# A change to a kernel

A Trainium2 kernel in raw Bass. Each change is traced through the code before it is run; then its result is given, and at the end why.

## The inputs

From the reference program:

~~~python
D_MODEL = 1024
BATCH = 1
SEQ = 256
DEPTH = 1
CTX_LEN = 256
GRID_W = 64
POOL_WINDOWS = (2, 4, 8, 16)
POOL_GROUPS = len(POOL_WINDOWS)
POOL_GROUP_DIM = 128
POOL_WIDTH = POOL_GROUPS * POOL_GROUP_DIM
GLA_HEADS = 4
GLA_DK = D_MODEL // 2
GLA_DV = D_MODEL
GLA_HK = GLA_DK // GLA_HEADS
GLA_HV = GLA_DV // GLA_HEADS
GLA_GATE_RANK = 16
GLA_GATE_NORMALIZER = 16.0
GLA_CHUNK = 64
N_BRANCHES = 2
IN_WIDTHS = (POOL_WIDTH, GLA_DK, GLA_DK, GLA_DV, GLA_DV, N_BRANCHES * D_MODEL, 2 * GLA_GATE_RANK)
IN_SPLITS = tuple(int(s) for s in np.cumsum(IN_WIDTHS)[:-1])
D_IN = int(sum(IN_WIDTHS))
N_GROUPS = 4
EXPERTS_PER_GROUP = 8
N_EXPERTS = N_GROUPS * EXPERTS_PER_GROUP
TOP_K_IN_GROUP = 2
D_EXPERT = D_MODEL // 2
MOD_CHUNKS = 6
EPS = 1e-6
DEPTH_2 = 2
CHUNK = 64
RMS_EPS = 1e-6
DN_WIDTH = D_MODEL // 2
DN_DHEAD = 128
DN_HEADS = DN_WIDTH // DN_DHEAD
DN_CONV = 4
SA_WIDTH = D_MODEL // 4
SA_DHEAD = 64
SA_HEADS = SA_WIDTH // SA_DHEAD
SA_DKV = SA_DHEAD
IDX_HEADS = 4
def setup_inputs(seed=0):
    out = dict(first_inputs(seed))
    for name, value in second_inputs(seed + 1).items():
        if name != "x":
            out[name + "_2"] = value
    return out
def setup_inputs(seed=0):
    import zlib
    import numpy as np
    out = dict(_drawn_inputs(seed))
    spreads = {}
    factors = {'router_grp_b': 8.0,
     'router_exp_b': 4.342,
     'hg_lb_2': 8.0,
     'hg_norm_2': 10.397,
     'gla_onorm_g': 2.914,
     'dn_norm_2': 5.892,
     'g_ffn_post_2': 3.044}
    for name, (base, spread) in spreads.items():
        noise = np.random.default_rng([zlib.crc32(name.encode()), seed]).standard_normal(out[name].shape)
        drawn = base * np.exp(spread * noise) if base else spread * noise
        out[name] = jnp.asarray(drawn.astype(out[name].dtype))
    for name, factor in factors.items():
        out[name] = (out[name] * factor).astype(out[name].dtype)
    return out
~~~

## The kernel

This version passes the check below. Parts that the changes do not touch are left out, as marked.

~~~python
from contextlib import ExitStack
import numpy as np
import concourse.bass as bass
from concourse import mybir
ALU = mybir.AluOpType
ACT = mybir.ActivationFunctionType
F32 = mybir.dt.float32
I32 = mybir.dt.int32
AX = mybir.AxisListType
P = 128
D = 1024
T = 256
KT = D // P
TT = T // P
# ... lines 15 to 24 left out
GH = 4
# ... lines 26 to 29 left out
N_EXP = 32
D_EXP = 512
SLOTS = 64
FEW = 32
FIXED, LARGE = 8, 8
# ... lines 35 to 53 left out
PER_LAYER = {
# ... lines 55 to 59 left out
    "gated": 11, "gelu_ready": 11, "gx_ready": 2, "h_ready3": 32, "hg_args": 1, "hg_exp": 3, "kdec_ready": 1,
    "kvb_ready": 6, "oa_ready": 1, "mixer_squares": 2, "oam_ready": 2, "oc_ready": 1,
    "p_arg": 2, "p_exp": 2, "part_sums": 16, "p_ready": 2, "qdec2_ready": 1, "qdec_ready": 1, "qk_levels": 2,
    "qk_normed": 2, "relu_used": 4, "rs_ready": 8, "sq_f": 12, "sq_x2": 8, "summed": 4,
    "x_new": 8, "zt_ready": 1,
# ... lines 65 to 72 stand in the diff
    same = (r // CH) == (c // CH)
    parts = {
        "ident": r == c,
        "ones": np.ones((P, P)),
        "eps": np.full((P, 1), EPS),
        "eps_squared": np.full((P, 1), EPS * EPS),
        "one": np.ones((P, 1)),
# ... lines 80 to 130 left out
def build(nc, W, out):
    offs, _ = constants()
    ctx = ExitStack()
    with ctx:
# ... lines 135 to 142 left out
        def C(name):
            a, n = offs[name]
            return cst[:, a:a + n]
# ... lines 146 to 170 left out
        PS = ctx.enter_context(nc.psum_tensor("PS", [P, 8, 512], F32))
# ... lines 172 to 179 left out
        wl = [sem(f"slab_in{i}") for i in range(3)]
# ... lines 181 to 186 left out
        psum_full = sem("psum_full")
        psum_free = [sem(f"psum_free{b}") for b in range(8)]
        bank_uses = [0] * 8
        units_done = [0]
        def S(name):
            return sem(name)
        class Phase:
            def __init__(self, banks):
                self.banks, self.at, self.layer = banks, {}, 0
            def bank(self, pe, key):
                b = self.banks[len(self.at) % len(self.banks)]
                if bank_uses[b]:
                    pe.wait_ge(psum_free[b], bank_uses[b])
                bank_uses[b] += 1
                units_done[0] += 1
                self.at[(self.layer, key)] = (units_done[0], b, bank_uses[b])
                return b
            def hold(self, pe, key):
                b = self.banks[len(self.at) % len(self.banks)]
                if bank_uses[b]:
                    pe.wait_ge(psum_free[b], bank_uses[b])
                bank_uses[b] += 1
                self.at[(self.layer, key)] = (None, b, bank_uses[b])
                return b
            def read(self, eng, key):
                u, b, _ = self.at[(self.layer, key)]
                eng.wait_ge(psum_full, u)
                return b
            def place(self, key):
                return self.at[(self.layer, key)][1]
            def freed(self, eng, key):
                _, b, use = self.at[(self.layer, key)]
                eng.wait_ge(psum_free[b], use)
        ph1, ph2, ph3 = Phase(range(1, 8)), Phase(range(4, 8)), Phase([4, 5, 6, 7, 0, 1, 2, 3])
        def th(t):
            return slice(t * P, (t + 1) * P)
# ... lines 223 to 238 left out
        hboth = A1.take(KT, 2 * T)
        vtok = A1.take(4, GDV)
        kT = A1.take(GH, 2 * T)
# ... lines 242 to 290 left out
        thousands = lambda v: [v[:, i * 1024:(i + 1) * 1024].rearrange("p (k c) -> p k c", k=4) for i in range(v.shape[1] // 1024)]
        flat_qT, flat_vtok = qT.rearrange("p h t -> p (h t)"), vtok.rearrange("p a b -> p (a b)")
# ... lines 293 to 298 left out
        fives = lambda v: [v[:, i * 512:(i + 1) * 512].rearrange("p (k c) -> p k c", k=4) for i in range(v.shape[1] // 512)]
        first_sum = sb("first_sum", [P, 4, P])[:, :, :]
# ... lines 301 to 306 left out
        def seven_rows(name, k, t):
            if name == "gate":
                return hboth[:, 4 * k:4 * k + 4, T + t * P:T + (t + 1) * P]
# ... lines 310 to 313 left out
        def seven_products(key, n):
            return 14 + 7 * SEVEN.index(key) + n
        def seven_held(key, n):
            return 6 + 4 * SEVEN.index(key) + n
        def seven_sums(key, n):
            return 4 + 4 * SEVEN.index(key) + n
# ... lines 320 to 325 stand in the diff
        csil_kept = small[:, 8:16]
        otok_rstd = small[:, 0:8].rearrange("p (h t) -> p h t", h=GH)
        def mod(m, v, k):
            return mods[:, 8 * m + k, v:v + 1]
        A2 = Area(arena, ARENA)
        h2T = A2.take(KT, T)
        h2n = A2.take(KT, T)
        h2t = A2.take(TT, D)
# ... lines 334 to 337 left out
        ytok = A2.take(D)
        PT = A2.take(T)
        hid_few = hid.rearrange("p f s -> p (f s)")[:, 0:4 * SLOTS].rearrange("p (f s) -> p f s", f=4)
        sel = A2.take(TT, 2, SLOTS)
# ... lines 342 to 348 left out
        mx1 = A2.take(4)
# ... lines 350 to 355 left out
        m32 = [M2.take(TT, N_EXP) for _ in range(8)]
        ranks = M2.take(TT, N_EXP)
        weights = small[:, 0:TT * N_EXP].rearrange("p (t n) -> p t n", t=TT)
        part2 = hidt.rearrange("p (t i c) -> p t i c", t=TT, i=2)
# ... lines 360 to 363 left out
        ranks_at = M3.take(TT, N_EXP)
# ... lines 365 to 502 left out
        SL1 = [("k", 0, cols(win, K0)), ("v", 0, cols(win, V0)), ("v", 1, cols(win, V0 + 512)),
# ... lines 504 to 510 left out
        for n, after in enumerate((("u", 0), ("gate", 0), ("gate", 1), ("gate", 3))):
# ... lines 512 to 514 left out
        where1 = {(n, j): i for i, (n, j, _) in enumerate(SL1)}
# ... lines 516 to 538 left out
        before1 = (0, 64, 64)
# ... lines 540 to 542 left out
        last_unit1 = {}
# ... lines 544 to 548 left out
        for name, a, b_ in (("bi", BQI0, BKI0), ("aq", AQ0, AK0), ("ak", AK0, AV0), ("av", AV0, AZ0),
                            ("cqf", CQ0, CI0), ("cig", CI0, CI0 + 512), ("az", AZ0, AB0)):
# ... lines 551 to 567 left out
        def seven_quarter(key, v, k):
            return slot(where1[key])[:, 4 * k:4 * k + 4, T * v:T * (v + 1)]
        block = ctx.enter_context(nc.Block())
        @block.tensor
        def _(pe):
# ... lines 573 to 580 left out
            def slab(name, j, k=KT):
                i = where1[(name, j)]
                pe.wait_ge(wl[i % 3], before1[i % 3] + 16 * (i // 3 + 1))
                return slot(i, k)
# ... lines 585 to 601 left out
            def modulation(h, ns):
                for n in ns:
                    src, arrived, count = first_place(h, n)
                    pe.wait_ge(arrived, count)
                    for k in range(2):
                        for j in range(4):
                            last = mm(PS[32 * j:32 * (j + 1), 0, T * h:T * (h + 1)], csil[:, 2 * n + k, :],
                                      src[:, k, j // 2, (j % 2) * T:(j % 2 + 1) * T],
                                      start=(n == 0 and k == 0), stop=(n == FIRST_PIECES - 1 and k == 1),
                                      skip_group_check=True)
# ... lines 612 to 639 left out
            def when_ready(counts, view):
                seen = set()
                def rows(k):
                    if k not in seen:
                        seen.add(k)
                        for name, n in counts(k):
                            pe.wait_ge(S(name), n)
                    return view(k)
                return rows
# ... lines 649 to 656 left out
            def seven_project(name, j):
# ... lines 658 to 676 left out
                w4, b4 = summed(2), tokens(2)
# ... lines 678 to 681 left out
                w4, b4 = summed(3), tokens(3)
                pe.wait_ge(S("held_copied"), seven_held(key, 2))
                product(b_a, w4, b4)
                w4 = summed(4)
                pe.wait_ge(S("held_copied"), seven_held(key, 3))
                product(b_d, w4, rows(1, 1), end=True)
                b4 = tokens(4)
# ... lines 689 to 752 left out
            pe.wait_ge(S("tokens_summed"), 4)
            v_product("vD", v_tokens[3], v_quarter(1, 1), end=True, waits=lambda t: pe.wait_ge(S("held_copied"), 3 + t), ts=range(1))
# ... lines 755 to 757 left out
            v_product("vD", v_tokens[3], v_quarter(1, 1), end=True, waits=lambda t: pe.wait_ge(S("held_copied"), 3 + t), ts=range(1, 2))
            ph1.freed(pe, "lr_sum")
            for d in range(2):
                banks = [ph1.bank(pe, ("z", d, h)) for h in range(GH)]
# ... lines 762 to 808 left out
            pe.wait_ge(S("fourth_read"), 2)
# ... lines 810 to 855 left out
            w = slab("pbr", 0, 4)
            for g in range(4):
                tiles(ph1, ("pbr", g), [(slice(i * T, (i + 1) * T), lambda k, f=2 * g + i: w[:, k, f * P:(f + 1) * P],
                                         lambda k: yp[:, k, :]) for i in range(2)], 4)
            last_unit1[where1[("pbr", 0)]] = ("pbr", 3)
            modulation_turned(2)
# ... lines 862 to 881 stand in the diff
                b = ph2.bank(pe, ("route", t))
                for k in range(KT):
                    pe.wait_ge(S("h2_ready"), KT * t + k + 1)
                    mm(PS[:, b, 0:36], h2T[:, k, th(t)], rw[:, k, :], start=(k == 0), stop=False)
                mm(PS[:, b, 0:36], C("ones")[0:1, :], rb[0:1, :], start=False, stop=True).then_inc(psum_full, 1)
            def h2_turned(t):
                for g in range(2):
                    b = ph2.bank(pe, ("h2t", t, g))
# ... lines 890 to 926 stand in the diff
            rounds = pe.value_load(rounds_i[0:1, 0:1])
            def gather(i):
                pe.wait_ge(S("sel_ready"), i)
                for f in range(KT):
                    for t in range(TT):
                        last = mm(PS[:, 6 + f // 4, (f % 4) * P:(f % 4 + 1) * P], h2t[:, t, f * P:(f + 1) * P],
                                  sel[:, t].rearrange("p e s -> p (e s)"), start=(t == 0), stop=(t == TT - 1))
                    if f % 4 == 3:
                        last.then_inc(S("gathered"), 1)
            def scatter(f):
                return mm(PS[:, f // 2, (f % 2) * T:(f % 2 + 1) * T], ytok[:, f * P:(f + 1) * P], PT,
                          start=False, stop=False, skip_group_check=True)
# ... lines 939 to 1121 left out
            for l in range(LAYERS):
# ... lines 1123 to 1373 left out
                def attended(j, tiles_):
                    w = slab3("out", j)
                    for i in tiles_:
                        for k in (4, 5):
                            mm(PS[:, b_out[j], th(i)], w[:, k, th(i)], cat[:, k, th(0)], start=(i == 0 and k == 4), stop=False,
                               skip_group_check=True)
# ... lines 1380 to 1482 left out
                def seven(j):
                    pe.wait_ge(S("held_copied"), held_due(j, 3))
                    product(ph3.place(("A", j)), summed(j, 3), tsum[:, 2])
                def five_and_six(j):
                    b = ph3.hold(pe, ("D", j))
                    w4 = summed(j, 1)
# ... lines 1489 to 1491 left out
                    w4 = summed(j, 2)
                    pe.wait_ge(S("held_copied"), held_due(j, 1))
                    product(ph3.place(("A", j)), w4, tsum[:, 1])
                def four(j):
                    pe.wait_ge(S("fourth_read"), due("fourth_read", j - FIRST_SUMMED + 1))
                    product(ph3.place(("A", j)), raw(j, 1, 1), tsum[:, 3], end=True)
                def three(j):
# ... lines 1499 to 1517 left out
                def down_product(name, s):
                    if s == 0:
                        ph3.hold(pe, ("down", name))
                    if name in ("one", "two"):
                        pe.wait_ge(S("gated"), due("gated", 2 * s + 2))
                        k = ("one", "two").index(name)
                        w4, b4 = down_quarter(s, 0, k), gated[:, 4 * s + 2 * k:4 * s + 2 * k + 2, th(0)]
                    elif name == "four":
                        w4, b4 = down_quarter(s, 1, 1), down_tokens(s, 4)
                    elif name == "three":
                        w4, b4 = down_summed(s, 4), gated[:, 4 * s + 2:4 * s + 4, th(1)]
                    else:
                        n = ("five", "six", "seven").index(name) + 1
                        w4, b4 = down_summed(s, n), down_tokens(s, n)
# ... lines 1532 to 1591 left out
        def _(sp):
# ... lines 1593 to 1603 left out
            def key_half(h):
                ks = slice(KT // 2 * h, KT // 2 * (h + 1))
                sp.dma_start(slot(0)[:, ks], SL1[0][2][:, ks]).then_inc(wl[0] if h else first_keys_in, 16)
# ... lines 1607 to 1615 left out
            for i, (name, j, src) in enumerate(SL1[1:], 1):
                if i < 3:
                    sp.wait_ge(S("mod_read"), 2 * i)
                else:
# ... lines 1620 to 1628 left out
                    if SL1[i - 3][0] == "v":
                        sp.wait_ge(S("sum_products"), 14 if SL1[i - 3][1] else 4)
                        sp.wait_ge(S("weights_summed"), 4)
                    elif SL1[i - 3][0:2] in SEVEN:
                        sp.wait_ge(S("sum_products"), seven_products(SL1[i - 3][0:2], 7))
                        sp.wait_ge(S("weights_summed"), seven_sums(SL1[i - 3][0:2], 4))
                    elif SL1[i - 3][0] == "mod":
                        sp.wait_ge(S("mod_rows"), KT + MOD_SLABS[SL1[i - 3][1]][-1] + 1)
                    else:
                        ph1.read(sp, last_unit1[i - 3])
                sp.dma_start(slot(i, src.shape[1]), src).then_inc(wl[i % 3], 16)
# ... lines 1640 to 1660 left out
            sp.wait_ge(S("mod_turned"), 4)
            fetch(5, *first[5])
            fetch_spare(0, second[0])
            sp.wait_ge(S("sum_products"), seven_products(("gbr", 1), 7))
# ... lines 1665 to 1671 stand in the diff
                if i == len(SL1) - 3:
                    sp.wait_ge(S("mixed_ready"), 4)
                    fetch_spare(1, second[1])
            def fetch_spare_w3(src):
# ... lines 1676 to 1754 left out
            for l in range(LAYERS):
                ph3.layer = l
                for i, (name, j, parts) in enumerate(SL3):
                    if l == 0 and i in (0, 2):
                        sp.wait_ge(w3_read if i else w1_read, visits)
                    if l or i >= 3:
# ... lines 1761 to 1764 left out
                        elif SL3[before][0] == "up":
                            n = SL3[before][1] - FIRST_SUMMED + 1
                            sp.wait_ge(S("sum_products"), products_due("four", SL3[before][1]))
                            sp.wait_ge(S("weights_summed"), due("weights_summed", 4 * n))
                        elif SL3[before][1] < DOWN_SUMMED:
                            sp.wait_ge(S("sum_products"), products_due("four", f"d{SL3[before][1]}"))
                            sp.wait_ge(S("weights_summed"),
# ... lines 1772 to 1788 left out
        def _(act):
# ... lines 1790 to 1922 left out
                    A(dst, pair_of_tiles(ph1.place((bank, key))), ACT.Copy).then_inc(S("held_copied"), 1)
# ... lines 1924 to 2012 left out
            for l in range(LAYERS):
# ... lines 2014 to 2064 left out
                for q_ in range(2):
                    act.wait_ge(S("conv_ready"), due("conv_ready", q_ + 1))
                    four = slice(4 * q_, 4 * q_ + 4)
# ... lines 2068 to 2167 left out
                two = lambda b: PS[:, b, 0:T].rearrange("p (i c) -> p i c", i=2)
# ... lines 2169 to 2176 left out
                for j in range(FIRST_SUMMED, FFT // 2 + 2):
# ... lines 2178 to 2181 left out
                    def hold(n, step, at):
                        act.wait_ge(S("sum_products"), products_due(step, j))
                        A(held[:, n, j % 2], two(ph3.place((at, j))), ACT.Copy).then_inc(S("held_copied"), 1)
# ... lines 2185 to 2226 left out
        def _(dve):
# ... lines 2228 to 2300 left out
                V.tensor_tensor(v_weights[n], a, b, op).then_inc(S("weights_summed"), 1)
# ... lines 2302 to 2317 left out
                V.tensor_tensor(v_tokens[n], a, b, op).then_inc(S("tokens_summed"), 1)
# ... lines 2319 to 2417 left out
            def seven_weight_sums(key, ns):
                i, to = where1[key], seven_weights[key]
                (a11, a12), (a21, a22) = [[seven_quarter(key, v, k) for k in range(2)] for v in range(2)]
                for n in ns:
                    if n == 1:
                        dve.wait_ge(wl[i % 3], before1[i % 3] + 16 * (i // 3 + 1))
                    elif n % 2 == 0:
                        dve.wait_ge(S("weights_summed"), seven_sums(key, n - 1))
                    a, b_, op = ((a21, a22, ALU.add), (to[0], a11, ALU.subtract), (a11, a21, ALU.subtract),
                                 (a12, to[1], ALU.subtract))[n - 1]
                    V.tensor_tensor(to[n - 1], a, b_, op).then_inc(S("weights_summed"), 1)
            def seven_tokens_summed(key, ns):
                name, to = key[0], seven_tokens[key[0]]
                for n in ns:
                    if n % 2 == 0:
                        dve.wait_ge(S("tokens_summed"), seven_token_sums(key, n - 1))
                    a, b_ = ((seven_rows(name, 0, 1), seven_rows(name, 0, 0)), (seven_rows(name, 1, 1), to[0]),
                             (seven_rows(name, 1, 1), seven_rows(name, 0, 1)), (seven_rows(name, 1, 0), to[1]))[n - 1]
                    V.tensor_tensor(to[n - 1], a, b_, ALU.subtract).then_inc(S("tokens_summed"), 1)
            def seven_added(key):
                for bank, v, t, held, product in (("B", 0, 0, 1, 2), (None, 1, 1, 4, 0), ("D", 0, 1, 2, 6)):
                    place = seven_place(key, v, t)
                    dve.wait_ge(S("held_copied"), seven_held(key, held))
                    if bank:
                        dve.wait_ge(S("sum_products"), seven_products(key, product))
# ... lines 2443 to 2446 left out
            for h in range(GH):
                if h >= 2:
                    ph1.read(dve, ("o", h - 2))
                banks = [ph1.read(dve, ("kv", h, n)) for n in range(4)]
# ... lines 2451 to 2458 left out
                update(0, 1).then_inc(psum_free[banks[1]], 1)
                update(1, 1).then_inc(psum_free[banks[0]], 1)
                for n in range(2):
                    ph1.freed(dve, ("kv", h, n))
                update(0, 2).then_inc(psum_free[banks[2]], 1)
                update(1, 2).then_inc(psum_free[banks[3]], 1)
# ... lines 2465 to 2508 left out
            V.tensor_tensor(pooled, pooled, hboth[:, 0:4, 0:T], ALU.subtract).then_inc(S("pooled_ready"), 1)
# ... lines 2510 to 2530 left out
            dve.wait_ge(S("sum_products"), seven_products(("gate", 3), 7))
# ... lines 2532 to 2534 left out
            for g in range(4):
                seven_weight_sums(("gbr", 0), (g + 1,))
                b = ph1.read(dve, ("pbr", g))
                V.tensor_tensor(mixed[:, 2 * g:2 * g + 2, :], PS[:, b, :].rearrange("p (j t) -> p j t", j=2),
# ... lines 2539 to 2545 stand in the diff
                if j == 0:
                    ph1.freed(dve, ("A", ("gate", 3)))
                ph1.freed(dve, ("D", unit))
                o = 4 * j
                link(V.tensor_tensor(sg[:, o:o + 2, :], sg[:, o:o + 2, :], gates(8 + o), ALU.mult))
                V.tensor_tensor(mixed[:, o:o + 2, :], mixed[:, o:o + 2, :], sg[:, o:o + 2, :], ALU.add)\
                    .then_inc(S("mixed_ready"), 1)
                late = seven_place(unit, 1, 1)
                V.tensor_tensor(late, late, gates(10 + o)[:, :, th(1)], ALU.mult)
                dve.wait_ge(S("sum_products"), seven_products(unit, 7))
                b = ph1.place(("A", unit))
                V.tensor_tensor(seven_place(unit, 1, 0), pair_of_tiles(b), gates(10 + o)[:, :, th(0)], ALU.mult)\
                    .then_inc(psum_free[b], 1)
# ... lines 2559 to 2581 stand in the diff
                                           ALU.mult, ALU.mult).then_inc(S("normed2"), 1)
            def first_of_max(view, out, t, n, scratch):
                top, place = scratch[:, t:t + 1], m1[9][:, t:t + 1]
                link(V.tensor_reduce(top, view, AX.X, ALU.max))
                link(V.scalar_tensor_tensor(out, view, top, C("desc")[:, 0:n], ALU.is_equal, ALU.mult))
                link(V.tensor_reduce(place, out, AX.X, ALU.max))
                link(V.tensor_scalar(out, out, place, None, ALU.is_equal))
            def choose(t):
                b = ph2.read(dve, ("route", t))
# ... lines 2591 to 2593 left out
                link(V.tensor_tensor(m32[1][:, t].rearrange("p (g e) -> p g e", g=N_GRP),
                                     PS[:, b, N_GRP:N_GRP + N_EXP].rearrange("p (g e) -> p g e", g=N_GRP),
                                     m8[3][:, t].unsqueeze(2).broadcast_to([P, N_GRP, 8]), ALU.add))
                first_of_max(m32[1][:, t], m32[2][:, t], t, N_EXP, m1[1])
                link(V.scalar_tensor_tensor(m32[3][:, t], m32[2][:, t], -2 * BIG, m32[1][:, t], ALU.mult, ALU.add))
                first_of_max(m32[3][:, t], m32[4][:, t], t, N_EXP, m1[4])
                V.tensor_tensor(m32[0][:, t], m32[2][:, t], m32[4][:, t], ALU.add).then_inc(S("routing"), 1)
# ... lines 2601 to 2645 stand in the diff
            V.tensor_copy(late_visit, mx1[:, 2:3]).then_inc(S("rounds_ready"), 1)
            dve.wait_ge(S("route_exp"), 2)
            link(V.tensor_reduce(m1[5], m8[1], AX.X, ALU.add))
            link(V.tensor_scalar(m1[6], m1[3], 1.0, None, ALU.add))
# ... lines 2650 to 2652 left out
            link(V.tensor_tensor(m32[5], m32[2], m1[5].unsqueeze(2).broadcast_to([P, TT, N_EXP]), ALU.mult))
            link(V.tensor_tensor(m32[6], m32[4], m1[6].unsqueeze(2).broadcast_to([P, TT, N_EXP]), ALU.mult))
            link(V.tensor_tensor(weights_at[:, :, 0:FIXED], m32[5][:, :, 0:FIXED], m32[6][:, :, 0:FIXED], ALU.add))
            V.tensor_scalar(ranks, m32[7], -1.0, None, ALU.add)
            V.tensor_tensor(weights, m32[5], m32[6], ALU.add).then_inc(S("rounds_ready"), 1)
# ... lines 2658 to 2662 left out
            def places(r):
# ... lines 2664 to 2666 left out
                V.tensor_reduce(place_of[:, 0:sorted_n], order_at, AX.X, ALU.add).then_inc(S("rank_steps"), 1)
                dve.wait_ge(S("rank_steps"), dve.snap(r * 4 + 2))
                V.tensor_tensor(order_at, across(place_of[:, 0:sorted_n]), along(C("iota")[:, 0:sorted_n]), ALU.is_equal)\
                    .then_inc(S("rounds_ready"), 1)
            def weigh(m, two):
                dve.wait_ge(S("sel_ready"), m)
                V.tensor_tensor(selw, sel, weights_at[:, :, two].unsqueeze(3).broadcast_to([P, TT, 2, SLOTS]),
                                ALU.mult).then_inc(S("selw_ready"), 1)
            def weigh_four(m, four):
                dve.wait_ge(S("sel_ready"), m)
                V.tensor_tensor(by_four(selw), by_four(sel), spread(weights_at, four), ALU.mult).then_inc(S("selw_ready"), 1)
# ... lines 2678 to 2695 left out
            def y_high(i, to=slice(0, P), src=slice(0, P)):
                dve.wait_ge(y_full, i)
                V.tensor_copy(ytok[to, 512:1024], PS[src, 7, :]).then_inc(S("y_hi"), 1)
# ... lines 2699 to 2706 left out
            def four(i0, m, following):
# ... lines 2708 to 2755 left out
            for l in range(LAYERS):
# ... lines 2757 to 3043 left out
                def part_sums(n, t, name, counts, src):
# ... lines 3045 to 3063 left out
                def weight_sum(j, n):
                    m = j - FIRST_SUMMED
                    i = where3[("up", j)] if j <= LAST_UP else where3[("down", j - LAST_UP - 1)]
                    if j <= LAST_UP:
                        quarter = ring[:, i % 3, :].rearrange("p (v k q) -> p v k q", v=2, k=2)
                        (a11, a12), (a21, a22) = [[quarter[:, v, k, :] for k in range(2)] for v in range(2)]
                        to = [wsum[:, m % 3, q_, :] for q_ in range(4)]
                    else:
                        quarter = slot(i, 4).rearrange("p (k a) (v c) -> p v k a c", k=2, v=2)
                        (a11, a12), (a21, a22) = [[quarter[:, v, k] for k in range(2)] for v in range(2)]
                        to = [wsum[:, m % 3, q_, :].rearrange("p (a c) -> p a c", a=2) for q_ in range(4)]
# ... lines 3075 to 3081 left out
                    a, b_, op = ((a21, a22, ALU.add), (to[0], a11, ALU.subtract), (a11, a21, ALU.subtract),
                                 (a12, to[1], ALU.subtract))[n - 1]
                    V.tensor_tensor(to[n - 1], a, b_, op).then_inc(S("weights_summed"), 1)
# ... lines 3085 to 3095 left out
                two = lambda b: PS[:, b, 0:T].rearrange("p (i c) -> p i c", i=2)
# ... lines 3097 to 3107 left out
                for j in range(FIRST_SUMMED, FFT // 2 + 2):
                    m = j - 2
                    if m >= FIRST_SUMMED:
                        dve.wait_ge(S("held_copied"), held_due(m, 3))
                        dve.wait_ge(S("sum_products"), products_due("three", m))
                        b = ph3.place(("D", m))
                        V.tensor_tensor(upc[:, m % 2, 0:2, th(1)], held[:, 2, m % 2], two(b), ALU.add).then_inc(psum_free[b], 1)
# ... lines 3115 to 3118 left out
                    if j < FFT // 2:
# ... lines 3120 to 3122 left out
                        dve.wait_ge(S("held_copied"), held_due(j, 1))
                        dve.wait_ge(S("sum_products"), products_due("two", j))
# ... lines 3125 to 3127 left out
                    if FIRST_SUMMED < j <= FFT // 2:
                        dve.wait_ge(S("held_copied"), held_due(j - 1, 2))
                        dve.wait_ge(S("sum_products"), products_due("seven", j - 1))
                        V.tensor_tensor(upc[:, (j - 1) % 2, 2:4, th(1)], held[:, 1, (j - 1) % 2],
                                        two(ph3.place(("A", j - 1))), ALU.add).then_inc(S("fourth_read"), 1)
# ... lines 3133 to 3148 left out
                def gathered(out, other, name, frees=True):
                    dve.wait_ge(S("sum_products"), products_due(name, f"d{DOWN_SUMMED - 1}"))
# ... lines 3151 to 3158 left out
                gathered(part_of(0, 0), four_tiles(first_part), "two")
                gathered(four_tiles(U2), four_tiles(first_part), "six")
                ph3.freed(dve, ("down", "six"))
                gathered(four_tiles(U3), four_tiles(U2), "seven")
                ph3.freed(dve, ("down", "seven"))
                gathered(part_of(1, 0), four_tiles(U3), "four")
                gathered(four_tiles(U4), four_tiles(U2), "five", False)
                gathered(part_of(1, 1), four_tiles(U3), "five")
                gathered(part_of(0, 1), four_tiles(U4), "three")
# ... lines 3168 to 3214 left out
        def _(pool):
            pool.wait_ge(S("zeroed"), 2)
            pool.wait_ge(wl[where1[("k", 0)]], before1[0] + 16)
# ... lines 3218 to 3221 left out
            ph1.freed(pool, "colsL")
            pool.wait_ge(S("mixed_ready"), 4)
            gf = colA("final_norm_g", 0, KT)
            link(nc.gpsimd.tensor_tensor(g2e, gf, gf, ALU.mult))
# ... lines 3226 to 3232 stand in the diff
            across = lambda v: v.unsqueeze(1).broadcast_to([P, 12, n])
            pool.wait_ge(S("rounds_ready"), 4)
            def by_order(to, values):
                for r in (slice(0, 12), slice(12, 24)):
# ... lines 3237 to 3240 left out
                    link(G.tensor_tensor(to[:, r], order_by[:, :, 0], order_by[:, :, 2], ALU.add))
            G.tensor_copy(by_place[:, 0:FIXED], C("iota")[:, 0:FIXED])
            by_order(by_place[:, FIXED:], C("iota")[:, FIXED:N_EXP])
# ... lines 3244 to 3248 left out
            for t in range(TT):
                for i in range(2):
# ... lines 3251 to 3254 left out
                    pool.sem_inc(S("part_sums"), 1)
            for l in range(LAYERS):
# ... lines 3257 to 3280 left out
                def sum_tokens():
                    pool.wait_ge(S("h_ready3"), due("h_ready3", 4 * KT))
                    b11, b12, b21, b22 = [hT[:, 4 * k:4 * k + 4, th(t)] for k in range(2) for t in range(2)]
                    nc.gpsimd.tensor_tensor(tsum[:, 0], b12, b11, ALU.subtract).then_inc(S("tokens_summed"), 1)
                    pool.wait_ge(S("tokens_summed"), due("tokens_summed", 1))
                    nc.gpsimd.tensor_tensor(tsum[:, 1], b22, tsum[:, 0], ALU.subtract).then_inc(S("tokens_summed"), 1)
                    nc.gpsimd.tensor_tensor(tsum[:, 2], b22, b12, ALU.subtract).then_inc(S("tokens_summed"), 1)
                    pool.wait_ge(S("tokens_summed"), due("tokens_summed", 2))
                    nc.gpsimd.tensor_tensor(tsum[:, 3], b21, tsum[:, 1], ALU.subtract).then_inc(S("tokens_summed"), 1)
                sum_tokens()
                def sum_gated(s):
                    b11, b12, b21, b22 = [gated[:, 4 * s + 2 * k:4 * s + 2 * k + 2, th(t)] for k in range(2) for t in range(2)]
                    to = [tokens_at[s][:, n] for n in range(4)]
                    done = lambda n: pool.wait_ge(S("gated_sums"), due("gated_sums", 4 * s + n))
                    nc.gpsimd.tensor_tensor(to[0], b12, b11, ALU.subtract).then_inc(S("gated_sums"), 1)
                    done(1)
                    nc.gpsimd.tensor_tensor(to[1], b22, to[0], ALU.subtract).then_inc(S("gated_sums"), 1)
                    nc.gpsimd.tensor_tensor(to[2], b22, b12, ALU.subtract).then_inc(S("gated_sums"), 1)
                    done(2)
                    nc.gpsimd.tensor_tensor(to[3], b21, to[1], ALU.subtract).then_inc(S("gated_sums"), 1)
                pool.wait_ge(S("summed"), due("summed", 2))
                for s in range(DOWN_SUMMED):
                    pool.wait_ge(S("gated"), due("gated", 2 * s + 2))
                    if s in (1, 2):
                        pool.wait_ge(S("sum_products"), products_due("four", LAST_UP))
                    elif s == 3:
                        pool.wait_ge(S("sum_products"), products_due("three", LAST_UP))
# ... lines 3308 to 3331 left out
~~~

## The check

Each version is built for the chip and then run in the instruction-level simulator with its race detector on. The run must end, and the outputs must be finite and agree with the reference within bounds. A version can fail by a data race, a semaphore race, a deadlock, NaN or inf, wrong values, a read of memory that it has not written, or a refusal by the build. The simulator fills memory that was never written with NaN and refuses most reads of bytes that still belong to an earlier tile.

## Change 1, to the kernel above

~~~diff
--- before.py
+++ after.py
@@ -65,8 +65,8 @@
     "weights_summed": 52, "tapped": 18, "tokens_summed": 4, "sum_products": 91, "held_copied": 27, "fourth_read": 9, "value_conv": 9,
 }
 SEVEN = (("gate", 2), ("gate", 3), ("gbr", 0), ("gbr", 1))
-AHEAD = {"part_sums": 2 * TT, "sum_products": 14 + 7 * len(SEVEN), "weights_summed": 4 + 4 * len(SEVEN), "tokens_summed": 12,
-         "held_copied": 6 + 4 * len(SEVEN), "fourth_read": 2}
+AHEAD = {"part_sums": 2 * TT, "sum_products": 28 + 7 * len(SEVEN), "weights_summed": 12 + 4 * len(SEVEN), "tokens_summed": 16,
+         "held_copied": 6 + 4 * len(SEVEN), "fourth_read": 12}
 def constants():
     i = np.arange(P)
     r, c = i[:, None], i[None, :]
@@ -320,6 +320,21 @@
         def seven_token_sums(key, n):
             return (8 if key[0] == "gbr" else 4) + n
         mixed = krt.rearrange("p d t n -> p (d t n)").rearrange("p (j t) -> p j t", j=KT)
+        flat_kT = kT.rearrange("p h t -> p (h t)")
+        out_weights = [
+            thousands(flat_kT[:, 1024:2048]) + [hboth[:, 4:8, 0:T]] + thousands(flat_kT[:, 0:1024]) + thousands(flat_vtok[:, 0:1024]),
+            thousands(flat_vtok[:, 1024:2048]) + [hboth[:, 4:8, T:2 * T], hboth[:, 0:4, T:2 * T]] + thousands(flat_vtok[:, 2048:3072])]
+        out_tokens = [first_sum, hboth[:, 0:4, 0:P], hboth[:, 0:4, P:T]] + fives(flat_vtok[:, 3072:3584])
+        OUT_STEPS = ("one", "two", "six", "seven", "four", "five", "three")
+        READS = ("one", "six", "seven", "five")
+        def out_rows(k, t):
+            return mixed[:, 4 * k:4 * k + 4, th(t)]
+        def out_product(step, j):
+            return 14 + 7 * len(SEVEN) + 2 * OUT_STEPS.index(step) + j + 1
+        def out_read(step, j):
+            return 2 + 2 * READS.index(step) + j + 1
+        def out_sums(j, n):
+            return 4 + 4 * len(SEVEN) + 4 * j + n
         lastx = small[:, 16:48].rearrange("p (d h n) -> p d h n", d=2, h=GH)
         dec = ada[:, 4:8, :].rearrange("p a b -> p (a b)").rearrange("p (d h n) -> p d h n", d=2, h=GH)
         lastc = small[:, 48:52]
@@ -862,20 +877,51 @@
             pe.wait_ge(S("og_ready"), 1)
             for j in range(2):
                 seven_project("gbr", j)
-            mixed_rows = when_ready(lambda k: (("mixed_ready", k // 2 + 1),), lambda k: mixed[:, k, :])
-            def wo_unit(t, j, between=None):
-                w = slab("wo", j)
-                b = ph2.bank(pe, ("wo", t, j))
-                for i in range(4):
-                    if i == 2 and between:
-                        between()
+            def out_steps(step):
+                for j in range(2):
+                    if step == "one":
+                        slab("wo", j)
+                        pe.wait_ge(S("mixed_ready"), 2)
+                        ph1.hold(pe, ("A", "wo", j))
+                        w4, b4 = seven_quarter(("wo", j), 0, 0), out_rows(0, 0)
+                    elif step == "two":
+                        pe.wait_ge(S("mixed_ready"), 4)
+                        ph1.hold(pe, ("B", "wo", j))
+                        w4, b4 = seven_quarter(("wo", j), 0, 1), out_rows(1, 0)
+                    else:
+                        if step != "four":
+                            n = ("five", "six", "seven", "three").index(step) + 1
+                            pe.wait_ge(S("weights_summed"), out_sums(j, n))
+                            w4 = out_weights[j][n - 1]
+                        else:
+                            w4 = seven_quarter(("wo", j), 1, 1)
+                        if step != "three":
+                            n = ("five", "six", "seven", "four").index(step) + 1
+                            pe.wait_ge(S("tokens_summed"), 12 + n)
+                            b4 = out_tokens[n - 1]
+                        else:
+                            b4 = out_rows(1, 1)
+                        if step == "five":
+                            ph1.hold(pe, ("D", "wo", j))
+                        else:
+                            pe.wait_ge(S("fourth_read"), out_read(
+                                {"six": "one", "seven": "six", "four": "seven", "three": "five"}[step], j))
+                    bank = {"two": "B", "five": "D", "three": "D"}.get(step, "A")
+                    for i in range(2):
+                        for k in range(4):
+                            last = mm(PS[:, ph1.place((bank, "wo", j)), th(i)], w4[:, k, th(i)], b4[:, k, :],
+                                      start=(step in ("one", "two", "five") and i == 0 and k == 0),
+                                      stop=(step in ("two", "four", "three") and i == 1 and k == 3), skip_group_check=True)
+                    last.then_inc(S("sum_products"), 1)
+            def h2_sums(b, t):
+                if t:
                     for k in range(KT):
-                        last = mm(PS[:, b, th(i)], w[:, k, th(i)], mixed_rows(k)[:, th(t)], start=(k == 0), stop=(k == KT - 1))
-                last.then_inc(psum_full, 1)
-            def h2_sums(b, t):
-                for i in range(2):
-                    pe.wait_ge(S("h2_parts"), 2 * t + i + 1)
-                    last = mm(PS[:, b, 0:P], C("ones"), part2[:, t, i, :], start=(i == 0), stop=(i == 1))
+                        pe.wait_ge(S("sq2"), TT + k // 4 + 1)
+                        last = mm(PS[:, b, 0:P], C("ones"), h2n[:, k, th(t)], start=(k == 0), stop=(k == KT - 1))
+                else:
+                    for i in range(2):
+                        pe.wait_ge(S("h2_parts"), i + 1)
+                        last = mm(PS[:, b, 0:P], C("ones"), part2[:, t, i, :], start=(i == 0), stop=(i == 1))
                 last.then_inc(psum_full, 1)
             def route(t):
                 pe.wait_ge(router_in, 16 + 64)
@@ -890,37 +936,34 @@
                     for k in range(4):
                         last = nc.tensor.transpose(PS[:, b, k * P:(k + 1) * P], h2T[:, 4 * g + k, th(t)], C("ident"))
                     last.then_inc(psum_full, 1)
-            wo_unit(0, 0)
-            wo_unit(0, 1)
-            b_ms = ph2.bank(pe, ("ms2", 0))
-            wo_unit(1, 0, lambda: h2_sums(b_ms, 0))
+            for step in OUT_STEPS[0:6]:
+                out_steps(step)
+            h2_sums(ph2.bank(pe, ("ms2", 0)), 0)
+            out_steps("three")
             route(0)
-            wo_unit(1, 1)
-            for j in range(2):
-                last_unit1[where1[("wo", j)]] = ("wo", 1, j)
             h2_turned(0)
             h2_sums(ph2.bank(pe, ("ms2", 1)), 1)
             pe.wait_ge(S("zeroed"), 3)
             pe.wait_ge(S("mod_added"), 4)
             for b in range(1, 4):
                 pe.wait_ge(psum_free[b], bank_uses[b])
-            for b in range(4):
-                mm(PS[:, b, :], ytok[:, 0:P], ytok[:, 0:512], start=True, stop=True)
+            def clear(banks):
+                for z in banks:
+                    mm(PS[:, z, :], ytok[:, 0:P], ytok[:, 0:512], start=True, stop=True)
+            clear(range(1))
             route(1)
             h2_turned(1)
             b = ph2.bank(pe, "rank")
-            def add_nothing(banks):
-                for z in banks:
-                    mm(PS[:, z, :], ytok[:, 0:P], ytok[:, 0:512], start=False, stop=True, skip_group_check=True)
             pe.wait_ge(S("routing"), 1)
             mm(PS[:, b, 0:32], C("before"), m32[0][:, 0], start=True, stop=False, skip_group_check=True)
             for o in (32, 64):
                 mm(PS[:, b, o:o + 32], C("ones"), m32[0][:, 0], start=False, stop=False, skip_group_check=True)
-            add_nothing((0, 1))
+            clear(range(1, 3))
             pe.wait_ge(S("routing"), 2)
             mm(PS[:, b, 64:96], C("ones"), m32[0][:, 1], start=False, stop=False, skip_group_check=True)
             mm(PS[:, b, 32:64], C("before"), m32[0][:, 1], start=False, stop=True, skip_group_check=True).then_inc(psum_full, 1)
-            add_nothing((2, 3))
+            clear(range(3, 4))
+            mm(PS[:, 3, :], ytok[:, 0:P], ytok[:, 0:512], start=False, stop=True, skip_group_check=True)
             for _, key in list(ph2.at):
                 ph2.freed(pe, key)
             pe.wait_ge(S("rounds_ready"), 1)
@@ -1665,7 +1708,8 @@
             fetch(3, *first[3])
             for i in range(len(SL1) - 3, len(SL1)):
                 if SL1[i][0] == "wo":
-                    ph2.read(sp, last_unit1[i])
+                    sp.wait_ge(S("sum_products"), out_product("four", SL1[i][1]))
+                    sp.wait_ge(S("weights_summed"), out_sums(SL1[i][1], 4))
                 else:
                     sp.wait_ge(S("weights_summed"), seven_sums(SL1[i][0:2], 4))
                 fetch(i % 3, *first[i % 3])
@@ -2539,7 +2583,25 @@
                                 gates(2 * g), ALU.mult).then_inc(psum_free[b], 1)
             ph1.freed(dve, ("pbr", 3))
             modulate(2)
+            def out_weight_sums(j, ns):
+                i, to = where1[("wo", j)], out_weights[j]
+                (a11, a12), (a21, a22) = [[seven_quarter(("wo", j), v, k) for k in range(2)] for v in range(2)]
+                for n in ns:
+                    if n == 1:
+                        dve.wait_ge(wl[i % 3], before1[i % 3] + 16 * (i // 3 + 1))
+                    elif n % 2 == 0:
+                        dve.wait_ge(S("weights_summed"), out_sums(j, n - 1))
+                    a, b_, op = ((a21, a22, ALU.add), (to[0], a11, ALU.subtract), (a11, a21, ALU.subtract),
+                                 (a12, to[1], ALU.subtract))[n - 1]
+                    V.tensor_tensor(to[n - 1], a, b_, op).then_inc(S("weights_summed"), 1)
+            def out_tokens_summed(n):
+                if n % 2 == 0:
+                    dve.wait_ge(S("tokens_summed"), 12 + n - 1)
+                a, b_ = ((out_rows(0, 1), out_rows(0, 0)), (out_rows(1, 1), out_tokens[0]),
+                         (out_rows(1, 1), out_rows(0, 1)), (out_rows(1, 0), out_tokens[1]))[n - 1]
+                V.tensor_tensor(out_tokens[n - 1], a, b_, ALU.subtract).then_inc(S("tokens_summed"), 1)
             seven_weight_sums(("gbr", 1), range(1, 5))
+            out_weight_sums(0, range(1, 4))
             for j in range(2):
                 unit = ("gbr", j)
                 seven_added(unit)
@@ -2559,23 +2621,38 @@
                 ph1.freed(dve, ("A", unit))
                 V.tensor_tensor(mixed[:, o + 2:o + 4, :], mixed[:, o + 2:o + 4, :], sg[:, o + 2:o + 4, :], ALU.add)\
                     .then_inc(S("mixed_ready"), 1)
-            V.memset(ytok[:, 0:512], 0.0).then_inc(S("zeroed"), 1)
+                if j == 0:
+                    out_weight_sums(0, range(4, 5))
+                    out_weight_sums(1, range(1, 5))
+            dve.wait_ge(S("mixed_ready"), 4)
+            out_tokens_summed(1)
+            out_tokens_summed(2)
             link(V.scalar_tensor_tensor(ada[:, 2, :], mods[:, 32:40, 0], 1.0, colA("norm2_g", 0, 8), ALU.add, ALU.mult))
-            def x1_half(t, j):
-                b = ph2.read(dve, ("wo", t, j))
-                for i in range(4):
-                    k = 4 * j + i
+            def x1_part(step, j):
+                bank, v, t = {"one": ("A", 0, 0), "two": ("B", 0, 0), "six": ("A", 0, 1), "seven": ("A", 1, 1),
+                              "four": ("A", 1, 0), "five": ("D", 1, 1), "three": ("D", 0, 1)}[step]
+                dve.wait_ge(S("sum_products"), out_product(step, j))
+                if step in ("two", "five", "three"):
+                    dve.wait_ge(S("fourth_read"), out_read({"two": "one", "five": "seven", "three": "six"}[step], j))
+                b = ph1.place((bank, "wo", j))
+                for i in range(2):
+                    k = 4 * j + 2 * v + i
                     ins = V.scalar_tensor_tensor(xT[:, k, th(t)], PS[:, b, th(i)], mod(2, 0, k), xT[:, k, th(t)],
                                                  ALU.mult, ALU.add)
-                ins.then_inc(psum_free[b], 1)
-                ph2.freed(dve, ("wo", t, j))
+                ins.then_inc(S("fourth_read") if step in READS else psum_free[b], 1)
+            def x1_done(t, j):
+                if t:
+                    dve.wait_ge(S("fourth_read"), out_read("five", j))
+                else:
+                    ph1.freed(dve, ("B", "wo", j))
+                ph1.freed(dve, ("D" if t else "A", "wo", j))
                 dve.sem_inc(S("x1_new"), 1)
-            def h2_norm(t):
+            def h2_parts_of(t):
                 for i in range(2):
                     dve.wait_ge(S("sq2"), 2 * t + i + 1)
                     V.tensor_reduce(part2[:, t, i, :], h2n[:, 4 * i:4 * i + 4, th(t)].rearrange("p k c -> p c k"),
                                     AX.X, ALU.add).then_inc(S("h2_parts"), 1)
-                dve.wait_ge(S("h2_parts"), 2 * t + 2)
+            def h2_norm(t):
                 dve.wait_ge(S("rstd2_ready"), t + 1)
                 for k in range(KT):
                     V.scalar_tensor_tensor(h2n[:, k, th(t)], xT[:, k, th(t)], ada[:, 2, k:k + 1], rstd2[:, th(t)],
@@ -2601,45 +2678,58 @@
                 ins = V.tensor_tensor(m8[0][:, t], groups, m1[0][:, t:t + 1].broadcast_to([P, N_GRP]), ALU.subtract)
                 ins.then_inc(psum_free[b], 1)
                 ph2.freed(dve, ("route", t))
-            x1_half(0, 0)
-            x1_half(0, 1)
+            for j in range(2):
+                x1_part("one", j)
+            out_tokens_summed(3)
+            out_tokens_summed(4)
+            for step in ("two", "six", "seven"):
+                for j in range(2):
+                    x1_part(step, j)
+            V.memset(ytok[:, 0:512], 0.0).then_inc(S("zeroed"), 1)
+            for j in range(2):
+                x1_part("four", j)
+                x1_done(0, j)
+            x1_part("five", 0)
+            h2_parts_of(0)
+            x1_part("five", 1)
             h2_norm(0)
-            x1_half(1, 0)
+            for j in range(2):
+                x1_part("three", j)
+                x1_done(1, j)
             choose(0)
-            x1_half(1, 1)
             h2_norm(1)
             choose(1)
             dve.sem_inc(S("route_arg"), 1)
             V.tensor_tensor(m1[2], m1[4], m1[1], ALU.subtract).then_inc(S("route_arg"), 1)
             b = ph2.read(dve, "rank")
             many, most = m32[1][:, 0, 0:sorted_n], m8[3].rearrange("p t n -> p (t n)")
-            link(V.tensor_reduce(mx1[:, 0:1], PS[:, b, 64:96], AX.X, ALU.max))
+            V.tensor_reduce(mx1[:, 0:1], PS[:, b, 64:96], AX.X, ALU.max)
+            link(V.scalar_tensor_tensor(m32[7], PS[:, b, 0:64].rearrange("p (t n) -> p t n", t=TT), 1.0, m32[0],
+                                        ALU.add, ALU.mult))
             V.tensor_scalar(many, PS[:, b, 64 + FIXED:96], float(FEW), None, ALU.is_gt)
-            link(V.tensor_tensor(most, mx1[:, 0:1].broadcast_to([P, 8]), C("thr"), ALU.is_gt))
+            V.tensor_tensor(most, mx1[:, 0:1].broadcast_to([P, 8]), C("thr"), ALU.is_gt)
+            link(V.tensor_scalar(ranks_at[:, :, 0:FIXED], m32[7][:, :, 0:FIXED], -1.0, None, ALU.add))
             V.tensor_reduce(mx1[:, 1:2], most[:, 0:8:2], AX.X, ALU.add)
             V.tensor_reduce(mx1[:, 2:3], most, AX.X, ALU.add)
             link(V.tensor_reduce(mx1[:, 3:4], many, AX.X, ALU.add))
+            def masks(two):
+                V.tensor_tensor(sel, C("iota").unsqueeze(1).unsqueeze(1).broadcast_to([P, TT, 2, SLOTS]),
+                                ranks_at[:, :, two].unsqueeze(3).broadcast_to([P, TT, 2, SLOTS]),
+                                ALU.is_equal).then_inc(S("sel_ready"), 1)
             V.tensor_tensor(mx1[:, 2:3], mx1[:, 2:3], mx1[:, 1:2], ALU.subtract)
+            masks(slice(0, 2))
             link(V.tensor_scalar(mx1[:, 3:4], mx1[:, 3:4], float(LARGE), None, ALU.is_gt))
             link(V.scalar_tensor_tensor(mx1[:, 1:2], mx1[:, 2:3], mx1[:, 3:4], mx1[:, 1:2], ALU.mult, ALU.add))
             V.tensor_copy(rounds_i, mx1[:, 1:2]).then_inc(S("rounds_ready"), 1)
             V.scalar_tensor_tensor(key[:, 0:sorted_n], PS[:, b, 64 + FIXED:96], float(SLOTS), C("iota")[:, FIXED:N_EXP],
-                                   ALU.mult, ALU.subtract)
-            V.scalar_tensor_tensor(m32[7], PS[:, b, 0:64].rearrange("p (t n) -> p t n", t=TT), 1.0, m32[0],
-                                   ALU.add, ALU.mult).then_inc(psum_free[b], 1)
+                                   ALU.mult, ALU.subtract).then_inc(psum_free[b], 1)
             ph2.freed(dve, "rank")
-            link(V.tensor_scalar(ranks_at[:, :, 0:FIXED], m32[7][:, :, 0:FIXED], -1.0, None, ALU.add))
-            def masks(two):
-                V.tensor_tensor(sel, C("iota").unsqueeze(1).unsqueeze(1).broadcast_to([P, TT, 2, SLOTS]),
-                                ranks_at[:, :, two].unsqueeze(3).broadcast_to([P, TT, 2, SLOTS]),
-                                ALU.is_equal).then_inc(S("sel_ready"), 1)
             by_four = lambda v: v.rearrange("p t e s -> p t (e s)").rearrange("p t (q s) -> p t q s", q=4)
             def spread(v, four):
                 return v[:, :, four].unsqueeze(3).broadcast_to([P, TT, 4, FEW])
             def masks_of_four(four):
                 V.tensor_tensor(by_four(sel), C("iota")[:, 0:FEW].unsqueeze(1).unsqueeze(1).broadcast_to([P, TT, 4, FEW]),
                                 spread(ranks_at, four), ALU.is_equal).then_inc(S("sel_ready"), 1)
-            masks(slice(0, 2))
             V.tensor_scalar(mx1[:, 2:3], mx1[:, 1:2], float(PAIRS), -3.0, ALU.mult, ALU.add)
             link(V.tensor_scalar(mx1[:, 0:1], mx1[:, 1:2], -32.0, float(LATE_BASE + 64), ALU.mult, ALU.add))
             V.tensor_copy(late_halves, mx1[:, 0:1])
@@ -3226,7 +3316,7 @@
             nc.gpsimd.tensor_tensor(gmix, gf, colsL[:, 0, 0:KT], ALU.mult).then_inc(S("g2_ready"), 1)
             nc.gpsimd.tensor_scalar(g2e, g2e, EPS, None, ALU.add).then_inc(S("g2_ready"), 1)
             pool.wait_ge(S("g2_ready"), 2)
-            ph2.read(pool, ("wo", 1, 1))
+            pool.wait_ge(S("sum_products"), out_product("three", 1))
             nc.gpsimd.tensor_copy(g2b, g2e.unsqueeze(2).broadcast_to([P, KT, P])).then_inc(S("g2_ready"), 1)
             G = nc.gpsimd
             n = sorted_n
~~~

### Trace

1. Hunks in order.
- `AHEAD`: `sum_products` 14→28, `weights_summed` 4→12, `tokens_summed` 12→16, `fourth_read` 2→12.
- Scratch `out_weights`, `out_tokens` in `kT`, `hboth`, `vtok`, `first_sum`; count helpers.
- PE `wo_unit` becomes `out_steps`: seven products per slab j in `ph1` banks A, B, D; `h2_sums` for t=1 reads `h2n` on `sq2`.
- PE order; `clear` replaces the four-bank clear and `add_nothing`.
- SP refetch of `wo` slots waits on `sum_products`, `weights_summed`.
- DVE weight and token sums.
- DVE `x1_part`, `x1_done`, `h2_parts_of`; `h2_parts` wait dropped.
- DVE order; `ytok` memset later; rank block reordered.
- Pool `g2b` wait.

2. Counts. `sum_products` base 14+28=42; `out_product` runs 43 ("one",0) to 56 ("three",1); `AHEAD` gives 28+28=56. PE issue order is steps by `OUT_STEPS`, j inside, matching. `weights_summed` base 20; DVE issues j=0 n=1..3, then n=4, then j=1 n=1..4: 21..28, `AHEAD` 28. `tokens_summed` 13..16, `AHEAD` 16. `fourth_read`: base 2 plus four `READS` times two gives 10, in DVE order one, six, seven, five, matching `out_read` 3..10.

3. Does `AHEAD["fourth_read"]` = 12 agree? The old value is 2. The new increments are only `ins.then_inc(S("fourth_read") if step in READS else psum_free[b], 1)`, 8 of them, so the phase ends at 10. No hunk adds two more. The other three entries rose by exactly their additions: 14, 8, 4. This one rose by 10. Is the old 2 the true earlier count? The passing PE waits `S("fourth_read"), 2`, and `out_read` itself takes base 2. The phase-three wait is `pe.wait_ge(S("fourth_read"), due("fourth_read", j - FIRST_SUMMED + 1))` in `four(j)`. The body of `due` is left out; the table's other entries equal the pre-layer totals, which supports the reading offset plus 9 per layer plus n.

4. Phase three with offset 12. With m = j − FIRST_SUMMED, `four(j)` needs 12+m+1. The printed increment comes from DVE at loop index j+1, after `sum_products` for "seven" of j: value 10+m+1. So `four(j)` now waits for the increment of j+2, which needs PE's `seven(j+2)`. First trip: needs 13, DVE has given 11 after seven(first). Earlier in the DVE loop, at index j+2, `products_due("three", m)` with that m = j is awaited before the increment at index j+3. Whether `three(j)` follows `four(j)` on PE is in left-out lines. Independently: last trip of the last layer needs 12+9L with n=9, and the semaphore ends at 10+9L. That needs n to reach 9; `PER_LAYER` gives 9 increments and `four(j)` indexes them one per j. Already n=8 in the last layer is out of reach. Also SP frees the ring slot only on `products_due("four", ...)`, and with three slots slab j+3 depends on it. PE stops at a `four` wait.

5. Algebra. With S1=a21+a22, S2=S1−a11, S3=a11−a21, S4=a12−S2; T1=b01−b00, T2=b11−T1, T3=b11−b01, T4=b10−T2. Bank A accumulates P1=a11·b00, then S2·T2, S3·T3, a22·T4. D holds S1·T1 then S4·b11. Output (v0,t0) = P1 + B. (v0,t1) = A after six + D after three. (v1,t1) = A after seven + D after five. (v1,t0) = A after four = U3 + a22·(b10−T2), Winograd's U3−P4. `xT` takes each part times the same gate, linearly. The values agree.

6. PSUM bits. `start` only at i=0,k=0; i=1 columns have cleared bits and overwrite; later steps accumulate. The Trainium skill, "PSUM — Partial Sum Buffer", states this and warns that two engines in one bank collide. Writes to A: six waits read one, seven read six, four read seven; D: three waits read five. Each DVE read waits its product. Closed.

7. Banks. `ph1` rotates 1..7; six holds are distinct. `ph2` uses 4..7 and waits `psum_free`. `ms2,0` takes bank 4 before "three". If bank 4 is a D bank, it is freed only after "three", issued later on PE: a cycle. If it is A or B, it is freed after four or two, which need no `h2_sums`. The value of `len(ph1.at)` is not formable from the printed lines. That cycle would also be a hang.

8. Same-engine `xT` updates. two after one waits `fourth_read` one; five after seven; three after six. `x1_done(0,j)` waits B and A freed, then `sem_inc`; `x1_done(1,j)` waits read five and D freed. Ordered.

9. Scratch reuse. `out_weight_sums(0, 1..3)` writes `kT` halves and `hboth[:,4:8,0:T]` while the gbr products run. `seven_weights` and `seven_tokens` placement is left out; the name `flat_kT` is new. j=1 sums write `vtok` 1024:3072 and `hboth` upper columns after `("A", unit)` is freed for gbr 0, during gbr 1. Token sums follow `mixed_ready` 4, after all gbr products. A conflict here cannot be shown or excluded. Shapes: weights [4,256], tokens [4,128], as used by `w4[:,k,th(i)]`, `b4[:,k,:]`.

10. Moved `ytok` memset. It sits after x1 seven; A2 overlays A1. PE four then still reads `vtok` 3072:3584, and five and three read `hboth`, `first_sum`, `vtok` 0:1024 and 2048:3072. `ytok`'s offset depends on left-out takes. Similarly `h2n` (A2 2048:4096) and `h2T` (0:2048) are written for t=0 while "three" may run; three reads `vtok` and `mixed`, and `hboth` readers (five: j=0 `kT`, j=1 `vtok`) have finished six and seven. The scratch choice keeps `hboth` to S2, S3, T2, T3, used in six and seven only. A1 lines are partly hidden.

11. `h2n` overwrite. t=0: the dropped wait is covered by `rstd2_ready`, which follows `h2_sums`, which waits `h2_parts`. t=1: PE reads squares on `sq2` 3, 4; `rstd2_ready` 2 follows `psum_full` of those matmuls, before the overwrite. `h2_parts` ends at 2, and no printed wait asks more.

12. Clears. Banks 0..3 each get one `start=True` zero matmul before `rounds_ready`; waits on `psum_free` 1..3 precede them. Matmuls complete in program order per the Trainium skill, "TensorE: Matmul & The Clock Gate".

13. Rank block. `most` reads `mx1[:,0:1]` after the link on `m32[7]`; `ranks_at` reads `m32[7]` after it; reductions follow the `ranks_at` link; `masks` follows a further link. `link`'s body is left out; the pattern of unlinked followed by linked exists. `many` overwrites `m32[1]` after the rank read. `masks` now raises `sel_ready` earlier; `gather` still follows `ph2.freed` and `rounds_ready`. `mx1[:,2:3]` subtract is covered by the following link.

14. SP and Pool. Slot reads end at four and at S4; both are awaited. Pool waits count 56, the last product.

15. Weighing. The possible races of steps 9 and 10 would come first but rest on hidden layouts. The `fourth_read` offset is two above the increments given, on every schedule, so a phase-three `four` wait is expected never to be met. The forecast is a hang.

Verdict before the run: it deadlocks (chance of passing: 6 in 100).

### Result

The version deadlocked.

~~~text
DeadlockException: Deadlock detected!
simulate(): machine quiescent with 11 timeline(s) still parked — deadlock:
  Core 0: PE waits for DVE, DVE waits for PE.
  The program has branches, so an instruction said to be still to come may never run.
  Core 0: PE is stuck at I-3891 (EventSemaphore, just before kernel.py:1518): fourth_read (Sem148) is 11 and must be >= 13. DVE I-10812 (TensorTensor, kernel.py:3221) would add 1, but comes 14 instructions after I-10791, where DVE is stuck; 16 more instructions would add to it.
  Core 0: DVE is stuck at I-10791 (TensorTensor, kernel.py:3204): sum_products (Sem142) is 65 and must be >= 67. PE I-3899 (Matmult, kernel.py:1518) would add 1, but comes 8 instructions after I-3891, where PE is stuck; 172 more instructions would add to it.
  Core 0: ACT is stuck at I-8608 (Activation, kernel.py:2240): sum_products (Sem142) is 65 and must be >= 66. PE I-3899 (Matmult, kernel.py:1518) would add 1, but comes 8 instructions after I-3891, where PE is stuck; 172 more instructions would
~~~

## Trying a fix

Steps 3 and 4 found this fault: `AHEAD["fourth_read"]` is 12 while the earlier increments end at 10. The message shows it: `fourth_read` is 11 and PE must see at least 13, the very numbers of step 4. The entry must be 10; the other raised entries match step 2.

~~~diff
--- before.py
+++ after.py
@@ -67,5 +67,5 @@
 SEVEN = (("gate", 2), ("gate", 3), ("gbr", 0), ("gbr", 1))
 AHEAD = {"part_sums": 2 * TT, "sum_products": 28 + 7 * len(SEVEN), "weights_summed": 12 + 4 * len(SEVEN), "tokens_summed": 16,
-         "held_copied": 6 + 4 * len(SEVEN), "fourth_read": 12}
+         "held_copied": 6 + 4 * len(SEVEN), "fourth_read": 10}
 def constants():
     i = np.arange(P)
~~~

With the entry at 10, PE's first `four` wait asks for 11, the value the semaphore already has in the message, so the cycle between PE and DVE opens. The run had passed the new `out_steps` phase without a reported race, which speaks for its scratch layout. The remaining risk is a fault later on, or wrong values, that the hang hid. Chance of passing: 88 in 100.

The patched version passed the check.

The run confirms the patch: with `"fourth_read": 10` the version ends, without a reported race and with values inside the bounds; it was not run on a chip. The patch cures the fault by making the offset equal the increments given before the layers. It gives up no part of the change and no overlap. The other raised entries already match their increments, so no other place needs mending.

## Why change 1 failed

The rule comes from the code: an `AHEAD` entry must equal the increments issued before the layers, because the waits inside the layers count on from it. Before the change the offset 2 equalled the increments given, so the unchanged wait in `four(j)` was met. A chip would hang too (not run): the Trainium skill, "Debugging Trainium Hangs", names unsatisfiable semaphore waits as a cause of hangs.

The trace in hindsight. Steps 3 and 4 decided it and hold. One clause of step 10 is false: five and three do not read `hboth`. Five reads `out_weights[j][0]` (`kT` 1024:2048 for j=0, `vtok` 1024:2048 for j=1) and `first_sum`; three reads `out_weights[j][3]` (`vtok` 0:1024 for j=0, 2048:3072 for j=1) and `mixed`. The `hboth` scratch is read on PE by six and seven only, as the end of that step says. This does not bear on the deadlock.

Steps 3 and 4 rested on the unprinted `due` and on the unprinted order of `three` and `four`; the message confirms the offset reading and the cycle between PE and DVE on the first trip. Steps 7, 9, 10 and 13 rested on left-out lines (bank rotation, scratch layouts, `link`). The patched version keeps all that code unchanged and passed, so the bank-4 cycle and the scratch races did not show in the simulator; on a chip they are not run.

To carry over. When a change adds increments to a semaphore whose later waits are computed from an offset table, count the new `then_inc` calls loop by loop and compare the sum with the semaphore's entry, whether the change edits that entry or not. An entry above the increments given leaves the later waits ahead of their producer, and an entry below them lets those waits pass early.
